# A change to a kernel

A Trainium2 kernel in Tile. Each change is traced through the code before it is run; then its result is given, and at the end why.

## The inputs

From the reference program:

~~~python
D_MODEL = 1024
BATCH = 1
SEQ = 1024
DEPTH = 1
CHUNK = 64
N_MEM = 256
EPS = 1e-6
ROPE_THETA = 10000.0
NEG = -1e30
A_HEADS = 4
A_DK = 64
A_DV = 2 * A_DK
A_QK_W = A_HEADS * 2 * A_DK
A_WIDTH = A_HEADS * A_DV
Q_BLOCK = 128
B_HEADS = 8
B_DH = 64
B_WIDTH = B_HEADS * B_DH
B_LEFT_CHUNKS = 8
B_MAX_REL = 256
X_HEADS = 4
X_DH = D_MODEL // X_HEADS
D_FF = -(-(8 * D_MODEL) // (3 * 256)) * 256
OFF_QA = 0
OFF_KA = OFF_QA + A_QK_W
OFF_VA = OFF_KA + A_QK_W
OFF_QB = OFF_VA + A_WIDTH
OFF_KB = OFF_QB + B_WIDTH
OFF_VB = OFF_KB + B_WIDTH
OFF_GA = OFF_VB + B_WIDTH
OFF_GB = OFF_GA + D_MODEL
IN_COLS = OFF_GB + D_MODEL
kernel_name = "hybrid_diffattn_chunkband_memxattn_swiglu"
_drawn_inputs = setup_inputs
def setup_inputs(seed: int = 0) -> dict:
    key = jax.random.key(seed)
    ks = jax.random.split(key, 24)
    nrm = lambda k, shape, sc: jax.random.normal(k, shape, jnp.float32) * sc
    gain = lambda k, shape: 1.0 + 0.05 * jax.random.normal(k, shape, jnp.float32)
    L = DEPTH
    return {
        "x": nrm(ks[0], (BATCH, SEQ, D_MODEL), 1.0),
        "mem": nrm(ks[1], (BATCH, N_MEM, D_MODEL), 1.0),
        "norm_mix_g": gain(ks[2], (L, D_MODEL)),
        "w_in": nrm(ks[3], (L, D_MODEL, IN_COLS), D_MODEL ** -0.5),
        "lam_q1": nrm(ks[4], (L, A_DK), 0.1),
        "lam_k1": nrm(ks[5], (L, A_DK), 0.1),
        "lam_q2": nrm(ks[6], (L, A_DK), 0.1),
        "lam_k2": nrm(ks[7], (L, A_DK), 0.1),
        "subln_g": gain(ks[8], (L, A_DV)),
        "rel_bias": nrm(ks[9], (L, B_HEADS, 2 * B_MAX_REL + 1), 0.1),
        "w_up_a": nrm(ks[10], (L, A_WIDTH, D_MODEL), A_WIDTH ** -0.5),
        "w_up_b": nrm(ks[11], (L, B_WIDTH, D_MODEL), B_WIDTH ** -0.5),
        "w_out": nrm(ks[12], (L, D_MODEL, D_MODEL), D_MODEL ** -0.5),
        "norm_cross_g": gain(ks[13], (L, D_MODEL)),
        "norm_mem_g": gain(ks[14], (L, D_MODEL)),
        "w_cq": nrm(ks[15], (L, D_MODEL, D_MODEL), D_MODEL ** -0.5),
        "w_ckv": nrm(ks[16], (L, D_MODEL, 2 * D_MODEL), D_MODEL ** -0.5),
        "w_co": nrm(ks[17], (L, D_MODEL, D_MODEL), D_MODEL ** -0.5),
        "norm_ffn_g": gain(ks[18], (L, D_MODEL)),
        "w_gate_up": nrm(ks[19], (L, D_MODEL, 2 * D_FF), D_MODEL ** -0.5),
        "w_down": nrm(ks[20], (L, D_FF, D_MODEL), D_FF ** -0.5),
        "norm_final_g": gain(ks[21], (D_MODEL,)),
    }
def setup_inputs(seed=0):
    import zlib
    import numpy as np
    out = dict(_drawn_inputs(seed))
    spreads = {}
    factors = {'lam_k1': 4.019,
     'lam_q2': 4.261,
     'rel_bias': 8.0,
     'norm_cross_g': 8.0,
     'norm_mem_g': 7.287,
     'norm_ffn_g': 8.0}
    for name, (base, spread) in spreads.items():
        noise = np.random.default_rng([zlib.crc32(name.encode()), seed]).standard_normal(out[name].shape)
        drawn = base * np.exp(spread * noise) if base else spread * noise
        out[name] = __import__('jax').numpy.asarray(drawn.astype(out[name].dtype))
    for name, factor in factors.items():
        out[name] = (out[name] * factor).astype(out[name].dtype)
    return out
~~~

## The kernel

This version passes the check below. Parts that the changes do not touch are left out, as marked.

~~~python
from contextlib import ExitStack
import numpy as np
import concourse.bass as bass
import concourse.tile as tile
from concourse import mybir
from concourse.masks import make_identity
F32 = mybir.dt.float32
F32R = mybir.dt.float32r
BF16 = mybir.dt.bfloat16
AF = mybir.ActivationFunctionType
ALU = mybir.AluOpType
AX = mybir.AxisListType
P = 128
S = 1024
D = 1024
NT = S // P
KT = D // P
HALF = 512
NMEM = 256
DFF = 2816
FT = DFF // P
# ... lines 22 to 28 stand in the diff
BW = (0.5, 0.9, 1.3, 1.3)
def build(tc, x, mem, wqk, wv, wg, wup, wout, wcq, wck, wcv, wco, wgu, wdn,
          bias, lamv, subln_g, g_mix, g_cross, g_mem, g_ffn, g_final, rope, out):
    nc = tc.nc
    pe, act, dve, pool, sp = nc.tensor, nc.scalar, nc.vector, nc.gpsimd, nc.sync
# ... lines 34 to 45 stand in the diff
    pool.memset(mhalf, -0.5)
    def acc_tile():
        return psum.tile([P, HALF], F32, name="acc", tag="acc", bufs=2)
    def big_tile():
        return psum.tile([P, 2, HALF], F32, name="s", tag="s", bufs=2)
    def tr_tile():
        return psum.tile([P, HALF], F32, name="tr", tag="tr", bufs=1)
    def av_tile():
        return psum.tile([P, HALF], F32, name="av", tag="av", bufs=1)
    def t1_tile(shape):
        return t1p.tile(shape, F32R, name="t1", tag="t1")
    def split(hi, lo, src, hi_eng, lo_eng):
        if hi_eng is act:
            act.copy(out=hi, in_=src)
        elif hi_eng is dve:
            dve.tensor_copy(out=hi, in_=src)
# ... lines 62 to 72 stand in the diff
        n = len(terms)
        for i, (lh, ll, rh, rl) in enumerate(terms):
            pe.matmul(acc, lh, rh, start=(i == 0), stop=False)
            pe.matmul(acc, ll, rh, start=False, stop=False)
            pe.matmul(acc, lh, rl, start=False, stop=(i == n - 1))
    def rstd_of(ss, n):
        ms = sm.tile([P, 1], F32, name="ms")
        pool.tensor_scalar(out=ms, in0=ss, scalar1=1.0 / n, scalar2=EPS, op0=ALU.mult, op1=ALU.add)
        r = sm.tile([P, 1], F32, name="rstd")
        pool.tensor_tensor(out=r, in0=ms, in1=mhalf, op=ALU.pow)
        return r
    def rms(xt, gbc, dst):
        ss = sm.tile([P, 1], F32, name="ss")
        act.activation(dst, xt, AF.Square, accum_out=ss)
        r = rstd_of(ss, D)
        dve.scalar_tensor_tensor(out=dst, in0=xt, scalar=r, in1=gbc, op0=ALU.mult, op1=ALU.mult)
    def norm_T(xt, gbc, xn, dst_of):
        rms(xt, gbc, xn)
        to_T(xn, dst_of)
    def to_T(xn, dst_of):
        for g in range(2):
            ps = (tr_tile if g == 0 else av_tile)()
# ... lines 95 to 109 stand in the diff
            h, o = divmod(tt, 4)
            return [self.t[k // 4, h, s][:, k % 4, o * P:(o + 1) * P] for s in range(2)]
    def proj_T(acc, w, src, h):
        prod(acc, [(w[:, 0, k * P:(k + 1) * P], w[:, 1, k * P:(k + 1) * P], *src.mov(k, h)) for k in range(KT)])
# ... lines 114 to 120 stand in the diff
            self.ahead = []
        def add(self, *jobs):
            self.q.extend(jobs)
        def first(self, *jobs):
            i = 1 if self.q and self.q[0].gen is not None else 0
            self.q[i:i] = jobs
        def step(self):
            j = self.q[0]
            if j.gen is None:
# ... lines 130 to 135 left out
            except StopIteration:
                j.done = True
                self.q.pop(0)
                return 0.0
        def fill(self, us):
            while us > 0 and self.q:
                us -= self.step()
        def need(self, *jobs):
            for j in jobs:
                while not j.done:
                    self.step()
        def drain(self):
            while self.q:
                self.step()
    class Job:
        def __init__(self, ws, fn):
            self.ws, self.fn, self.gen, self.done = ws, fn, None, False
# ... lines 153 to 156 left out
    class Units:
        def __init__(self, *srcs, hi_eng=act):
            self.srcs, self.t, self.hi_eng = srcs, None, hi_eng
# ... lines 160 to 171 left out
    feed = Feed()
    stage = []
    hT = HT(t1_tile)
    with tc.tile_pool(name="at", bufs=1, reuse_waits="tile") as at:
        stage[:] = [lambda: at.tile([P, HALF], F32, name="gst", tag="gst", bufs=2)]
        def v_jobs(g, nh, dv):
            ws = Units(wv[2 * g], wv[2 * g + 1], hi_eng=pool if g == 0 else act)
            vt = []
            def run(tt):
                def go(w):
                    if tt % 2 == 0:
                        vt.append(at.tile([P, 2, HALF], F32R, name="v", tag="v", bufs=4))
# ... lines 184 to 187 left out
                    dst = vt[tt // 2][:, tt % 2].rearrange("p (h s d) -> p s h d", s=2, d=dv)
# ... lines 189 to 199 left out
        class QK:
            def __init__(self, iq, ik, is_a):
                self.k = None
                self.q = {}
                uk, uq = Units(wqk[ik]), Units(wqk[iq])
                self.jobs = [Job(u, self.go(wh, h, is_a)) for h in range(2) for wh, u in (("k", uk), ("q", uq))]
            def go(self, which, h, is_a):
                def run(w):
                    acc = acc_tile()
                    yield from projT_steps(acc, w[0], hT, h)
                    hs = slice(h * HALF, (h + 1) * HALF)
# ... lines 211 to 219 left out
                    if is_a:
                        z = at.tile([P, HALF], F32, name="r1", tag="r1", bufs=2)
                        act.activation(z, acc, AF.Copy, scale=sc)
                        for b in range(4):
                            src, dst = b * 32, (b ^ 1) * 32
# ... lines 225 to 239 left out
            def scores(self, s, c, b, k0, nk):
# ... lines 241 to 244 left out
                for j in range(nb):
                    ks = self.k[:, c, k0 + j * w:k0 + (j + 1) * w]
# ... lines 247 to 249 left out
        class UnitA:
            def __init__(self, h, b, qk, v, vj):
                self.h, self.b, self.qk, self.v = h, b, qk, v
                self.pre_s = qk.jobs[:2] if b < 4 else qk.jobs
                self.pre_t = vj[:b + 1]
                self.weight = W0 + W1 * (b + 1) / 8
# ... lines 256 to 258 left out
                p = self.p = at.tile([P, 2, S], F32, name="pp", tag="pa", bufs=2)
# ... lines 260 to 275 left out
            def tr(self, k0):
# ... lines 277 to 281 left out
                pt = self.pt = at.tile([P, 2, HALF], F32R, name="pt", tag="pt", bufs=2)
# ... lines 283 to 314 left out
        class UnitB:
            def __init__(self, pair, c, j, qk, v, vj):
                self.pair, self.c, self.j, self.qk, self.v = pair, c, j, qk, v
                self.pre_s = qk.jobs[:2] if j < 2 else qk.jobs
                self.pre_t = vj[:2 * j + 2]
                self.weight = BW[j]
            def s(self):
# ... lines 322 to 329 left out
                pp = at.tile([P, 2, 640], F32, name="pb", tag="pa", bufs=2)
# ... lines 331 to 348 left out
            def tr(self, kt):
                j, ps = self.j, self.ps
                tr = tr_tile()
                pt = at.tile([P, 2, HALF], F32R, name="pt", tag="pt", bufs=2)
# ... lines 353 to 360 left out
                lo, hi = cells[0] * P, (cells[-1] + 1) * P
# ... lines 362 to 403 left out
        gbc = at.tile([P, D], F32, name="gbc", tag="yt", bufs=1)
        for tt in range(NT):
# ... lines 406 to 416 left out
        sp.dma_start(out=lv.rearrange("p a b -> p (a b)"), in_=lamv.partition_broadcast(P))
# ... lines 418 to 426 left out
        sp.dma_start(out=g08, in_=subln_g.partition_broadcast(P))
        pool.tensor_scalar(out=g08, in0=g08, scalar1=1.0 - LAM_INIT, scalar2=0.0, op0=ALU.mult, op1=ALU.add)
        cs = at.tile([P, 2, S], F32, name="cs", tag="cs", bufs=1)
        sp.dma_start(out=cs, in_=rope.rearrange("a p t -> p a t"))
# ... lines 431 to 437 left out
        def flush():
            nonlocal pend
            if pend:
                un, g, pt = pend
# ... lines 442 to 446 left out
        def ends(age):
            while ended and step - ended[0][0] >= age:
                ended.pop(0)[1].end()
        for n, (hi, u) in enumerate(flat):
            if u is heads[hi][0] and hi < 7:
                feed.first(*qks[hi + 1].jobs)
            if n + 1 < len(flat):
                nx = flat[n + 1][1]
                feed.need(*nx.pre_s)
                nx.s()
            if u is heads[hi][0] and hi % 2 == 0 and hi > 0:
                flush()
                feed.first(*vjs[hi // 2][0])
            gs = u.groups()
            for i, g in enumerate(gs):
                us = (FA if hi < 4 else FB) * u.weight / len(gs)
                step += 1
                feed.fill(us)
                ends(2)
                pt = u.tr(g)
                flush()
                if i == 0:
                    feed.need(*u.pre_t)
                pend = (u, g, pt)
# ... lines 471 to 525 stand in the diff
                for h in range(2):
                    hs = slice(h * HALF, (h + 1) * HALF)
                    prod(pp[:, h], [(w[:, 0, k * P:(k + 1) * P], w[:, 1, k * P:(k + 1) * P], ys[k][:, 0, hs], ys[k][:, 1, hs])
                                    for k in range(4 * i, 4 * i + 4)])
                dve.tensor_tensor(out=sg[i], in0=pp.rearrange("p a b -> p (a b)"), in1=sg[i], op=ALU.mult)
# ... lines 531 to 542 stand in the diff
            cnt[0] += 1
            return alt[cnt[0] % len(alt)]()
        def out_steps(sta, ws, n, cc, tt):
            acc = out_acc()
            yield from prod_steps(acc, [(*sta(k, tt), ws[k // 2][:, 0, (k % 2) * HALF:(k % 2 + 1) * HALF],
                                         ws[k // 2][:, 1, (k % 2) * HALF:(k % 2 + 1) * HALF]) for k in range(n)], 0.65)
            xr = xrow(tt)[:, cc * HALF:(cc + 1) * HALF]
            dve.tensor_tensor(out=xr, in0=xr, in1=acc, op=ALU.add)
        def add_out(*a):
            for _ in out_steps(*a):
                pass
# ... lines 554 to 570 stand in the diff
                split(kT[0][:, c], kT[1][:, c], acc[:, :NMEM], act, dve)
            return Job(Units(wck[c]), go)
        vps = {}
        def cv_job(cc, kg):
            def go(w):
# ... lines 576 to 582 stand in the diff
                    for i in range(2):
                        k = kg * 2 + i
                        lh, ll = (mT[s][:, k, mt * P:(mt + 1) * P] for s in range(2))
                        rh, rl = (w[:, s, i * HALF:(i + 1) * HALF] for s in range(2))
                        pe.matmul(pp[:, mt], lh, rh, start=(k == 0), stop=False)
                        pe.matmul(pp[:, mt], ll, rh, start=False, stop=False)
                        pe.matmul(pp[:, mt], lh, rl, start=False, stop=(k == KT - 1))
# ... lines 590 to 597 stand in the diff
                ws = [unit(wout[cc * 4 + kh * 2 + i]) for i in range(2)]
                if kh == 1 and cc == 0:
# ... lines 600 to 606 stand in the diff
                    add_out(lambda k, t: [mg[kh * 4 + k][:, s, t * P:(t + 1) * P] for s in range(2)], ws, 4, cc, tt)
                    if kh == 1 and cc == 1:
                        xn[tt] = row_tile()
                        rms(xrow(tt), gbc, xn[tt])
                        feed.fill(2.6)
                        if tt:
                            to_T(xn[tt - 1], h2.dst(tt - 1))
        feed.add(*(cv_job(cc, kg) for cc in range(2) for kg in range(4)))
        feed.fill(5)
        to_T(xn[NT - 1], h2.dst(NT - 1))
        feed.drain()
        qs, os_ = {}, {}
# ... lines 619 to 625 stand in the diff
                act.activation(q[:, 0, dt], acc, AF.Copy, scale=0.0625)
                dve.scalar_tensor_tensor(out=q[:, 1, dt], in0=acc, scalar=0.0625, in1=q[:, 0, dt].bitcast(F32),
                                         op0=ALU.mult, op1=ALU.subtract)
            return Job(Units(wcq[h * 2 + dt]), go)
        def o_sta(h):
            return lambda k, t: [os_[h + k // 2, t // 4][:, s, k % 2, (t % 4) * P:(t % 4 + 1) * P] for s in range(2)]
        def co_job(h, cc):
            def go(w):
                for tt in range(NT):
                    yield from out_steps(o_sta(h), w, 2, cc, tt)
            return Job(Units(wco[h * 2 + cc]), go)
        class UnitX:
            def __init__(self, h, hh):
                self.h, self.hh = h, hh
            def s(self):
                h, q = self.h, qs[self.h, self.hh]
                s = big_tile()
                sq = s.rearrange("p a (b m) -> p (a b) m", m=NMEM)
                for i in range(4):
                    ts = slice(i * P, (i + 1) * P)
# ... lines 646 to 652 stand in the diff
                rs = sm.tile([P, 4], F32, name="rs4")
                dve.reciprocal(rs, sums)
                for i in range(4):
# ... lines 656 to 668 stand in the diff
                for dt in range(2):
                    av = av_tile()
                    c0 = h * 256 + dt * P
                    prod(av, [(vm[0][:, kt, c0:c0 + P], vm[1][:, kt, c0:c0 + P], pts[kt][:, 0], pts[kt][:, 1]) for kt in range(2)])
                    split(o[:, 0, dt], o[:, 1, dt], av, act, dve)
                    feed.fill(1.3)
        alt[:] = [acc_tile]
        Q = {(h, hh): [q_job(h, hh, dt) for dt in range(2)] for h in range(4) for hh in range(2)}
        W = {h: [co_job(h, cc) for cc in range(2)] for h in range(2)}
        feed.add(*Q[0, 0])
        feed.drain()
        todo = []
        hq = {}
        def norms(n):
            while len(todo) > n:
                t, xn = todo.pop(0)
                half, o = divmod(t, 4)
                for g in range(2):
                    ps = (tr_tile if g == 0 else av_tile)()
# ... lines 688 to 699 stand in the diff
                    yield from out_steps(o_sta(2), w, 4, cc, tt)
                    if cc == 1:
# ... lines 702 to 708 stand in the diff
            return Job(Units(wco[4 + cc], wco[6 + cc]), go)
        for h in range(4):
            u0, u1 = UnitX(h, 0), UnitX(h, 1)
            u0.s()
            if 0 < h < 3:
                feed.add(*W[h - 1])
            feed.add(*Q[h, 1])
            feed.fill(26 if 0 < h < 3 else 6)
            if 0 < h < 3:
                feed.need(*W[h - 1])
            u0.t()
            feed.need(*Q[h, 1])
            u1.s()
            if h < 3:
                feed.add(*Q[h + 1, 0])
                feed.fill(6)
            else:
                feed.add(last_job(0, 0))
                feed.fill(8)
            u1.t()
            feed.drain()
# ... lines 730 to 736 stand in the diff
        norms(0)
        psctx.close()
        ff.run()
    ctx.close()
class FeedForward:
# ... lines 742 to 819 stand in the diff
            first = n in ff.FIRST
            if first:
# ... lines 822 to 835 stand in the diff
                if n in (1, 6, 5):
                    ff.act.copy(out=r, in_=acc)
                else:
                    ff.dve.tensor_tensor(out=r, in0=r, in1=acc, op=ALU.add)
    class Tile2:
# ... lines 841 to 846 stand in the diff
            p.read(n)
            g, u, ff = self.g, self.u, self.ff
            act, dve, pool, sp = ff.act, ff.dve, ff.pool, ff.sp
            if p is g:
                if n == 1:
                    self.down_weights()
                elif n == 7:
                    act.activation(g.r[1][:, 1], g.r[1][:, 1], AF.Silu)
                elif n == 3:
                    act.activation(g.r[0], g.r[0], AF.Silu)
                elif n == 4:
# ... lines 858 to 889 stand in the diff
                q = self.items[min(k, len(self.items) - 1)][1]
# ... lines 891 to 900 stand in the diff
                self.items += t.items(ns)
        self.loaded = []
        self.mov_early()
        for i in range(AHEAD):
# ... lines 905 to 939 stand in the diff
            make(i)
        xs = []
        sf = self.cst.tile([P, NT, 2], F32, name="sf")
        bks = {}
        fin = []
        def finish(row, o):
            for c in range(2):
                self.tc.keep_in_program_order(dve.scalar_tensor_tensor(
                    out=o[:, c], in0=xs[row][:, c], scalar=sf[:, row, 1:2], in1=gbc[:, c], op0=ALU.mult, op1=ALU.mult))
                sp.dma_start(out=self.out[row * P:(row + 1) * P, c * HALF:(c + 1) * HALF], in_=o[:, c])
        for i, (n, j) in enumerate(steps):
# ... lines 951 to 961 stand in the diff
            if first and j == 0:
                bks[b] = [self.bank() for _ in range(4)]
            hi, lo = ops.pop(i)
            for tt in range(4):
                ts = slice(tt * P, (tt + 1) * P)
                self.prod(bks[b][tt], (hi[:, 0, ts], lo[:, 0, ts]), (hi[:, 1], lo[:, 1]), first and j == 0,
                          j == FT // 2 - 1, not first)
            if j < FT // 2 - 1:
                continue
            for tt in range(4):
                half, c = {1: (0, 0), 2: (0, 0), 6: (0, 1), 5: (1, 1), 7: (1, 1), 3: (0, 1), 4: (1, 0)}[n]
# ... lines 973 to 979 stand in the diff
                    pool.tensor_tensor(out=s1, in0=s0, in1=s1, op=ALU.add)
                    pool.tensor_scalar(out=s1, in0=s1, scalar1=1.0 / D, scalar2=EPS, op0=ALU.mult, op1=ALU.add)
                    pool.tensor_tensor(out=s1, in0=s1, in1=self.mhalf, op=ALU.pow)
                    fin.append((row, o))
                    if tt:
                        finish(*fin[-2])
                    if tt == 3:
                        finish(*fin[-1])
def _cols(w, n=128):
    k, c = w.shape
    return np.ascontiguousarray(w.reshape(k // P, P, c // n, n).transpose(2, 1, 0, 3).reshape(c // n, P, -1))
def _rows(w):
    k, c = w.shape
    return np.ascontiguousarray(w.reshape(k // 256, 2, P, c // HALF, HALF).transpose(3, 0, 2, 1, 4).reshape(-1, P, D))
def _rope():
    pw = (10000.0 ** (np.arange(0, 64, 2) / 64)).astype(np.float32)
    inv = np.float32(1.0) / pw
    ang = (np.arange(S, dtype=np.float32)[:, None] * inv[None, :]).astype(np.float64)
    c, s = np.cos(ang).T.astype(np.float32), np.sin(ang).T.astype(np.float32)
    return np.ascontiguousarray(np.stack([np.concatenate([c, c, c, c]), np.concatenate([-s, s, -s, s])]))
def kernel(**inputs):
    import concourse.bacc as _bacc
    from concourse.bass_utils import run_bass_kernel_spmd as _run
    a = {k: np.asarray(v) for k, v in inputs.items()}
# ... lines 1004 to 1029 left out
    args = [nc.dram_tensor(k, v.shape, F32, kind="ExternalInput").ap() for k, v in arrays.items()]
    args.append(nc.dram_tensor("out_0_dram", (S, D), F32, kind="ExternalOutput").ap())
# ... lines 1032 to 1035 left out
~~~

## The check

Each version is built for the chip and then run in the instruction-level simulator with its race detector on. The run must end, and the outputs must be finite and agree with the reference within bounds. A version can fail by a data race, a semaphore race, a deadlock, NaN or inf, wrong values, a read of memory that it has not written, or a refusal by the build. The simulator fills memory that was never written with NaN and refuses most reads of bytes that still belong to an earlier tile. Tile gives a tile its slot at its first write; tiles of one tag take their slots in the order in which the code first writes them, while other ready work may be reordered; a deadlock over slots is found when the kernel is built. The race detector takes semaphore waits and drains, with what follows from them, as order. Queue order serves between TensorE's matmuls and transposes, except in the row-tile case below; on another engine it does not order a compute instruction's write after an earlier compute instruction's read, whatever the distance. It also counts as data races, when nothing orders them, two engines on one PSUM bank and 32-partition quadrant, reads included; two matmuls from different row tiles of one tiling mode into one bank and quadrant; and two Pool instructions in which different Q7 cores both read or both write the same 16 partitions, the cores being counted from each operand's start partition. A wait on an engine's compute instruction covers its earlier compute instructions. Most reads of SBUF or PSUM bytes last written under another tensor's name are refused, padding included.

## Change 1, to the kernel above

~~~diff
--- before.py
+++ after.py
@@ -22,7 +22,6 @@
 EPS = 1e-6
 NEG = -1e30
 LAM_INIT = 0.2
-NC = 50
 AHEAD = 4
 LAG = 1
 F0, FA, FB, W0, W1 = 3, 5.5, 3.8, 0.3, 1.2
@@ -34,12 +33,11 @@
     ctx = ExitStack()
     cst = ctx.enter_context(tc.tile_pool(name="cst", bufs=1))
     sm = ctx.enter_context(tc.tile_pool(name="sm", bufs=4))
-    dram = ctx.enter_context(tc.tile_pool(name="dr", bufs=1, space=bass.MemoryType.DRAM))
+    wp = ctx.enter_context(tc.tile_pool(name="wp", bufs=2))
+    t1p = ctx.enter_context(tc.tile_pool(name="t1", bufs=8))
     psctx = ExitStack()
     psum = psctx.enter_context(tc.tile_pool(name="ps", bufs=1, space=bass.MemoryType.PSUM))
-    early = ExitStack()
-    wp = early.enter_context(tc.tile_pool(name="wp", bufs=2))
-    t1p = early.enter_context(tc.tile_pool(name="t1", bufs=8))
+    dram = ctx.enter_context(tc.tile_pool(name="dr", bufs=1, space=bass.MemoryType.DRAM))
     ident = cst.tile([P, P], F32, name="ident")
     make_identity(nc, ident)
     mhalf = cst.tile([P, 1], F32, name="mhalf")
@@ -62,11 +60,10 @@
         else:
             pool.tensor_scalar(out=hi, in0=src, scalar1=1.0, scalar2=0.0, op0=ALU.mult, op1=ALU.add)
         lo_eng.tensor_tensor(out=lo, in0=src, in1=hi.bitcast(F32), op=ALU.subtract)
-    unit_tiles = [lambda: (wp.tile([P, D], F32, name="raw", tag="raw", bufs=2),
-                           wp.tile([P, 2, D], F32R, name="wsp", tag="wsp", bufs=3))]
     def unit(src, hi_eng=act):
-        raw, w = unit_tiles[0]()
+        raw = wp.tile([P, D], F32, name="raw", tag="raw", bufs=2)
         sp.dma_start(out=raw, in_=src)
+        w = wp.tile([P, 2, D], F32R, name="wsp", tag="wsp", bufs=3)
         split(w[:, 0], w[:, 1], raw, hi_eng, dve)
         return w
     def prod(acc, terms):
@@ -95,15 +92,15 @@
             for i in range(4):
                 k = g * 4 + i
                 pe.transpose(out=ps[:, i * P:(i + 1) * P], in_=xn[:, k * P:(k + 1) * P], identity=ident)
+            hi, lo = dst_of(g)
             v = ps.rearrange("p (a b) -> p a b", a=4)
-            for ks, hi, lo in dst_of(g):
-                split(hi, lo, v[:, ks], act, dve)
+            split(hi, lo, v, act, dve)
     class HT:
         def __init__(self, mk):
             self.t = {(g, h, s): mk([P, 4, HALF]) for h in range(2) for g in range(2) for s in range(2)}
         def dst(self, tt):
             h, o = divmod(tt, 4)
-            return lambda g: [(slice(0, 4), *(self.t[g, h, s][:, :, o * P:(o + 1) * P] for s in range(2)))]
+            return lambda g: tuple(self.t[g, h, s][:, :, o * P:(o + 1) * P] for s in range(2))
         def mov(self, k, h):
             return [self.t[k // 4, h, s][:, k % 4, :] for s in range(2)]
         def sta(self, k, tt):
@@ -114,7 +111,7 @@
     ya_d = [dram.tile([P, S], F32, name=f"ya{i}") for i in range(4)]
     yb_d = [dram.tile([P, S], F32, name=f"yb{i}") for i in range(4)]
     sg_d = [dram.tile([P, S], F32, name=f"sg{i}") for i in range(16)]
-    x_d = [dram.tile([P, D], F32, name=f"xd{i}") for i in range(NT)]
+    x_d = [dram.tile([P, 2, D], F32, name=f"xd{i}") for i in range(4)]
     class Feed:
         def __init__(self):
             self.q = []
@@ -471,55 +468,33 @@
         flush()
         feed.fill(2)
         ends(0)
-        feed.drain()
-    early.close()
     with tc.tile_pool(name="late", bufs=1, reuse_waits="tile") as lt:
-        def c_tile(shape, dt=F32, name="c"):
-            return lt.tile(shape, dt, name=name, tag="c", bufs=NC)
-        class Two:
-            def __init__(self, shape, name):
-                self.t = [c_tile(shape, F32R, name) for _ in range(2)]
-            def __getitem__(self, key):
-                return self.t[key[1]][(key[0], *key[2:])]
-        class Rows:
-            def __init__(self, n, shape, name):
-                self.per = shape[1]
-                self.t = [c_tile(shape, F32R, name) for _ in range(n // self.per)]
-            def __getitem__(self, key):
-                p, k, *rest = key
-                if isinstance(k, slice):
-                    i = k.start % self.per
-                    return self.t[k.start // self.per][(p, slice(i, i + k.stop - k.start), *rest)]
-                return self.t[k // self.per][(p, k % self.per, *rest)]
-        class HT2(HT):
-            def __init__(self):
-                self.t = {(g, h, s): Rows(4, [P, 2, HALF], "h2") for h in range(2) for g in range(2) for s in range(2)}
-            def dst(self, tt):
-                h, o = divmod(tt, 4)
-                return lambda g: [(ks, *(self.t[g, h, s][:, ks, o * P:(o + 1) * P] for s in range(2)))
-                                  for ks in (slice(0, 2), slice(2, 4))]
-        unit_tiles[0] = lambda: (c_tile([P, D], name="raw"), Two([P, D], "wsp"))
+        def t2_tile(shape):
+            return lt.tile(shape, F32R, name="t2", tag="t2", bufs=8)
+        stage[:] = [lambda: lt.tile([P, HALF], F32, name="gst", tag="xs", bufs=4)]
         def row_tile(name="xn"):
-            return c_tile([P, D], name=name)
+            return lt.tile([P, D], F32, name=name, tag="xn", bufs=3)
         def gain_tile(g):
             t = row_tile("gbc")
             sp.dma_start(out=t, in_=g.partition_broadcast(P))
             return t
         ys = []
         for src in ya_d + yb_d:
-            y = Two([P, S], "y")
+            y = t2_tile([P, 2, S])
             raw = y[:, 1].bitcast(F32)
             sp.dma_start(out=raw, in_=src)
             split(y[:, 0], y[:, 1], raw, act, dve)
             ys.append(y)
+        feed.drain()
         mg = []
         for c in range(8):
             w = unit(wup[c])
-            sg = [c_tile([P, S], name="sgt") for _ in range(2)]
+            sgt = lt.tile([P, 2, S], F32, name="sgt", tag="xs", bufs=4)
+            sg = [sgt[:, 0], sgt[:, 1]]
             for i in range(2):
                 sp.dma_start(out=sg[i], in_=sg_d[8 * i + c])
                 act.activation(sg[i], sg[i], AF.Sigmoid)
-            m = Two([P, S], "m")
+            m = t1_tile([P, 2, S])
             mg.append(m)
             for i in range(2):
                 pp = big_tile()
@@ -531,12 +506,12 @@
             pool.tensor_tensor(out=sg[0], in0=sg[0], in1=sg[1], op=ALU.add)
             split(m[:, 0], m[:, 1], sg[0], act, dve)
         xs = []
-        for tt in range(NT):
-            t = row_tile("xs")
-            sp.dma_start(out=t, in_=x[tt * P:(tt + 1) * P, :])
+        for i in range(4):
+            t = lt.tile([P, 2, D], F32, name="xs", tag="xs", bufs=4)
+            sp.dma_start(out=t, in_=x[i * 256:(i + 1) * 256, :].rearrange("(a p) d -> p a d", p=P))
             xs.append(t)
         def xrow(tt):
-            return xs[tt]
+            return xs[tt // 2][:, tt % 2]
         alt = [lambda: big_tile()[:, 0]]
         cnt = [0]
         def out_acc():
@@ -554,17 +529,16 @@
         mT, kT, vm = [], [], []
         def mem_norm():
             gm = gain_tile(g_mem)
-            mT.extend(Rows(8, [P, 4, NMEM], "mT") for _ in range(2))
+            mT.extend(t1_tile([P, 8, NMEM]) for _ in range(2))
             for mt in range(2):
                 t = row_tile("memt")
                 sp.dma_start(out=t, in_=mem[mt * P:(mt + 1) * P, :])
-                norm_T(t, gm, row_tile(), lambda g: [
-                    (slice(0, 4), *(mT[s][:, g * 4:(g + 1) * 4, mt * P:(mt + 1) * P] for s in range(2)))])
+                norm_T(t, gm, row_tile(), lambda g: tuple(mT[s][:, g * 4:(g + 1) * 4, mt * P:(mt + 1) * P] for s in range(2)))
         def ck_job(c):
             def go(w):
                 w = w[0]
                 if c == 0:
-                    kT.extend(Rows(8, [P, 4, NMEM], "kT") for _ in range(2))
+                    kT.extend(t1_tile([P, 8, NMEM]) for _ in range(2))
                 acc = acc_tile()
                 yield from prod_steps(acc[:, :NMEM], [(w[:, 0, k * P:(k + 1) * P], w[:, 1, k * P:(k + 1) * P], mT[0][:, k], mT[1][:, k])
                                                       for k in range(KT)], 0.33)
@@ -576,7 +550,7 @@
                 w = w[0]
                 if kg == 0:
                     if cc == 0:
-                        vm.extend(Rows(2, [P, 1, D], "vm") for _ in range(2))
+                        vm.extend(t1_tile([P, 2, D]) for _ in range(2))
                     vps[cc] = big_tile()
                 pp = vps[cc]
                 for mt in range(2):
@@ -590,8 +564,7 @@
                         yield 0.65
                 if kg == 3:
                     hs = slice(cc * HALF, (cc + 1) * HALF)
-                    for mt in range(2):
-                        split(vm[0][:, mt, hs], vm[1][:, mt, hs], pp[:, mt], act, dve)
+                    split(vm[0][:, :, hs], vm[1][:, :, hs], pp, act, dve)
             return Job(Units(wcv[cc * 4 + kg]), go)
         for kh in range(2):
             for cc in range(2):
@@ -600,7 +573,7 @@
                     mem_norm()
                 if kh == 1 and cc == 1:
                     gbc = gain_tile(g_cross)
-                    h2 = HT2()
+                    h2 = HT(t2_tile)
                     feed.add(*(ck_job(c) for c in range(8)))
                 xn = {}
                 for tt in range(NT):
@@ -619,7 +592,7 @@
         def q_job(h, hh, dt):
             def go(w):
                 if dt == 0:
-                    qs[h, hh] = Two([P, 2, HALF], "q")
+                    qs[h, hh] = t1_tile([P, 2, 2, HALF])
                 q = qs[h, hh]
                 acc = acc_tile()
                 yield from projT_steps(acc, w[0], h2, hh)
@@ -646,7 +619,7 @@
                     prod(sq[:, i], [(q[:, 0, dt, ts], q[:, 1, dt, ts], kT[0][:, h * 2 + dt], kT[1][:, h * 2 + dt]) for dt in range(2)])
                 mx = sm.tile([P, 4], F32, name="mx4")
                 dve.tensor_reduce(out=mx, in_=sq, axis=AX.X, op=ALU.max, negate=True)
-                p = self.p = c_tile([P, 4, NMEM], name="pc")
+                p = self.p = lt.tile([P, 4, NMEM], F32, name="pc", tag="xn", bufs=3)
                 sums = sm.tile([P, 4], F32, name="sum4")
                 for i in range(4):
                     act.activation(p[:, i], sq[:, i], AF.Exp, bias=mx[:, i:i + 1], accum_out=sums[:, i:i + 1])
@@ -656,13 +629,13 @@
                     pool.tensor_scalar(out=p[:, i], in0=p[:, i], scalar1=rs[:, i:i + 1], scalar2=0.0, op0=ALU.mult, op1=ALU.add)
             def t(self):
                 h, p = self.h, self.p
-                o = os_[h, self.hh] = Two([P, 2, HALF], "o")
+                o = os_[h, self.hh] = t1_tile([P, 2, 2, HALF])
                 pts = []
                 for kt in range(2):
                     tr = tr_tile()
                     for i in range(4):
                         pe.transpose(out=tr[:, i * P:(i + 1) * P], in_=p[:, i, kt * P:(kt + 1) * P], identity=ident)
-                    pt = c_tile([P, 2, HALF], F32R, "ptc")
+                    pt = lt.tile([P, 2, HALF], F32R, name="ptc", tag="xn", bufs=3)
                     split(pt[:, 0], pt[:, 1], tr, act, dve)
                     pts.append(pt)
                     feed.fill(1.3)
@@ -688,12 +661,10 @@
                     for i in range(4):
                         k = g * 4 + i
                         pe.transpose(out=ps[:, i * P:(i + 1) * P], in_=xn[:, k * P:(k + 1) * P], identity=ident)
-                    for i in range(2):
-                        if o == 0:
-                            hq[g * 4 + i * 2, half] = c_tile([P, 2, HALF], name="hq")
-                        (act.copy if i == 0 else dve.tensor_copy)(
-                            out=hq[g * 4 + i * 2, half][:, :, o * P:(o + 1) * P],
-                            in_=ps[:, i * 256:(i + 1) * 256].rearrange("p (a b) -> p a b", a=2))
+                    if o == 0:
+                        hq[g, half] = lt.tile([P, 4, HALF], F32, name="hq", tag="t2", bufs=8)
+                    (act.copy if g == 0 else dve.tensor_copy)(
+                        out=hq[g, half][:, :, o * P:(o + 1) * P], in_=ps.rearrange("p (a b) -> p a b", a=4))
         def last_job(hh, cc):
             def go(w):
                 for tt in range(hh * 4, hh * 4 + 4):
@@ -702,7 +673,8 @@
                         norms(1)
                         xn = row_tile()
                         rms(xrow(tt), gbc, xn)
-                        sp.dma_start(out=x_d[tt], in_=xrow(tt))
+                        if tt % 2:
+                            sp.dma_start(out=x_d[tt // 2], in_=xs[tt // 2])
                         todo.append((tt, xn))
                     else:
                         norms(0)
@@ -730,7 +702,16 @@
         gbc = gain_tile(g_ffn)
         feed.add(last_job(0, 1), last_job(1, 0))
         feed.drain()
-        ff = FeedForward(tc, c_tile, cst, sm, dram, hq, x_d, wgu, wdn, g_final, mhalf, out)
+        tiles = {
+            "hidden": lambda name, n: t1p.tile([P, 2, 2, HALF], F32R, name=name, tag="t1") if n in (5, 6, 7, 3) else
+            lt.tile([P, 2, 2, HALF], F32R, name=name, tag="t2", bufs=8),
+            "combo": lambda name: wp.tile([P, 2, 2, HALF], F32R, name=name, tag="wsp", bufs=3),
+            "pair": lambda name: lt.tile([P, 2, D], F32, name=name, tag="xs", bufs=4),
+            "four": lambda name: lt.tile([P, 4, HALF], F32, name=name, tag="t2", bufs=8),
+            "row": lambda name: lt.tile([P, 2, HALF], F32, name=name, tag="xn", bufs=3),
+            "sum": lambda name: wp.tile([P, 2, HALF], F32, name=name, tag="raw", bufs=2),
+        }
+        ff = FeedForward(tc, tiles, cst, dram, hq, x_d, wgu, wdn, g_final, mhalf, out)
         ff.before()
         feed.add(last_job(1, 1))
         feed.drain()
@@ -742,78 +723,74 @@
     ORDER = (1, 2, 6, 5, 7, 3, 4)
     BANK = {1: "a", 6: "a", 7: "a", 4: "a", 2: "d", 5: "c", 3: "c"}
     FIRST = (1, 2, 5)
-    def __init__(self, tc, c_tile, cst, sm, dram, hq, x_d, wgu, wdn, g_final, mhalf, out):
-        self.tc, self.c_tile, self.cst, self.sm = tc, c_tile, cst, sm
+    def __init__(self, tc, tiles, cst, dram, hq, x_d, wgu, wdn, g_final, mhalf, out):
+        self.tc, self.tiles, self.cst = tc, tiles, cst
         self.hq, self.x_d, self.wgu, self.wdn = hq, x_d, wgu, wdn
         self.g_final, self.mhalf, self.out = g_final, mhalf, out
         nc = tc.nc
         self.pe, self.act, self.dve, self.pool, self.sp = nc.tensor, nc.scalar, nc.vector, nc.gpsimd, nc.sync
-        self.a_d = [[dram.tile([P, 2, HALF], F32, name=f"ad{j}_{i}") for i in range(4)] for j in range(FT // 2)]
-        self.w_d = [[dram.tile([P, 2, HALF], F32, name=f"wd{j}_{i}") for i in range(2)] for j in range(FT // 2)]
+        self.a_d, self.s_d, self.w_d = ([dram.tile([P, 4, HALF], F32, name=f"{n}{j}") for j in range(FT // 2)]
+                                        for n in ("ad", "sd", "wd"))
         self.T = {}
-    def raw_tile(self, name="fr"):
-        return self.c_tile([P, 2, HALF], name=name)
-    def split_tile(self, name):
-        return self.c_tile([P, 2, HALF], F32R, name)
     def bank(self):
         return self.fps.tile([P, HALF], F32, name="bk", tag="bk", bufs=8)
-    def split(self, dst, src):
-        self.act.copy(out=dst[:, 0], in_=src)
-        self.dve.tensor_tensor(out=dst[:, 1], in0=src, in1=dst[:, 0].bitcast(F32), op=ALU.subtract)
+    def split(self, hi, lo, src):
+        self.act.copy(out=hi, in_=src)
+        self.dve.tensor_tensor(out=lo, in0=src, in1=hi.bitcast(F32), op=ALU.subtract)
     def prod(self, acc, l, r, start, stop, onto):
         mm = self.pe.matmul
         mm(acc, l[0], r[0], start=start, stop=False, skip_group_check=onto)
         mm(acc, l[1], r[0], start=False, stop=False, skip_group_check=onto)
         mm(acc, l[0], r[1], start=False, stop=stop, skip_group_check=onto)
     def quad(self, k, half):
-        return self.hq[k // 2 * 2, half][:, k % 2]
+        return self.hq[k // 4, half][:, k % 4:k % 4 + 2]
     def put(self, n, i, src):
-        self.T[n, i] = self.split_tile("T")
-        self.split(self.T[n, i], src)
+        t = self.T[n, i] = self.tiles["hidden"]("T", n)
+        self.split(t[:, 0], t[:, 1], src)
     def mov_early(self):
-        for i in range(4):
+        for i in (0, 2):
             self.put(1, i, self.quad(i, 0))
-        for i in range(4):
+        for i in (0, 2):
             self.put(2, i, self.quad(i + 4, 0))
     def mov_late(self):
         dve, pool, sub, quad = self.dve, self.pool, ALU.subtract, self.quad
-        for i in range(4):
+        for i in (0, 2):
             b11, b12, b22 = quad(i, 0), quad(i, 1), quad(i + 4, 1)
             dve.tensor_tensor(out=b11, in0=b12, in1=b11, op=sub)
-            pool.tensor_tensor(out=b12, in0=b22, in1=b12, op=sub)
             self.put(5, i, b11)
             dve.tensor_tensor(out=b11, in0=b22, in1=b11, op=sub)
             self.put(6, i, b11)
-        for i in range(4):
+            pool.tensor_tensor(out=b12, in0=b22, in1=b12, op=sub)
+        for i in (0, 2):
             b21 = quad(i + 4, 0)
             pool.tensor_tensor(out=b21, in0=b21, in1=quad(i, 0), op=sub)
             self.put(7, i, quad(i, 1))
-        for i in range(4):
+        for i in (0, 2):
             self.put(3, i, quad(i + 4, 1))
-        for i in range(4):
+        for i in (0, 2):
             self.put(4, i, quad(i + 4, 0))
     class Pair:
         def __init__(self, ff, f):
             self.ff, self.f = ff, f
         def load(self):
-            self.raw = [self.ff.raw_tile() for _ in range(2)]
+            self.raw = self.ff.tiles["pair"]("fr")
             for i in range(2):
-                self.ff.sp.dma_start(out=self.raw[i], in_=self.ff.wgu[self.f + i].rearrange("p (a b) -> p a b", a=2))
+                self.ff.sp.dma_start(out=self.raw[:, i], in_=self.ff.wgu[self.f + i])
             self.bk = {}
             self.w = {}
-        def make(self, n):
-            (a11, a12), (a21, a22) = ([r[:, 0], r[:, 1]] for r in self.raw)
+        def make(self, n, w, s1):
+            (a11, a12), (a21, a22) = ([self.raw[:, i, :HALF], self.raw[:, i, HALF:]] for i in range(2))
             pool, sub = self.ff.pool, ALU.subtract
             if n == 6:
-                self.s1 = self.ff.raw_tile("s1")[:, 0]
-                pool.tensor_tensor(out=self.s1, in0=a21, in1=a22, op=ALU.add)
+                self.s1 = s1
+                pool.tensor_tensor(out=s1, in0=a21, in1=a22, op=ALU.add)
                 pool.tensor_tensor(out=a21, in0=a11, in1=a21, op=sub)
-                pool.tensor_tensor(out=a11, in0=self.s1, in1=a11, op=sub)
+                pool.tensor_tensor(out=a11, in0=s1, in1=a11, op=sub)
             if n == 3:
                 pool.tensor_tensor(out=a12, in0=a12, in1=a11, op=sub)
             src = {1: a11, 2: a12, 6: a11, 7: a21, 3: a12, 4: a22}[n] if n != 5 else self.s1
-            w = self.w[n] = self.ff.split_tile("w")
-            self.ff.split(w, src)
+            self.w[n] = w
+            self.ff.split(w[:, 0], w[:, 1], src)
         def mm(self, n):
             ff = self.ff
             b = ff.BANK[n]
@@ -822,14 +799,16 @@
                 self.bk[b] = ff.bank()
             w = self.w[n]
             for i in range(4):
-                t = ff.T[n, i]
-                ff.prod(self.bk[b], [w[:, s, i * P:(i + 1) * P] for s in range(2)], [t[:, 0], t[:, 1]],
+                t = ff.T[n, i // 2 * 2]
+                ff.prod(self.bk[b], [w[:, s, i * P:(i + 1) * P] for s in range(2)], [t[:, s, i % 2] for s in range(2)],
                         first and i == 0, i == 3, not first)
         def read(self, n):
             ff = self.ff
             acc = self.bk[ff.BANK[n]]
             if n == 1:
-                self.r = [ff.raw_tile("r") for _ in range(2)]
+                self.r = [ff.tiles["sum" if self.f >= FT else "row"]("r"), None]
+            elif n == 5:
+                self.r[1] = ff.tiles["row"]("r")
             to = {1: (0, 0), 2: (0, 0), 6: (0, 1), 3: (0, 1), 5: (1, 1), 7: (1, 1)}.get(n)
             if to:
                 r = self.r[to[0]][:, to[1]]
@@ -841,6 +820,14 @@
         def __init__(self, ff, f):
             self.ff, self.f = ff, f
             self.g, self.u = ff.Pair(ff, f), ff.Pair(ff, FT + f)
+            self.w = {}
+        def make(self, p, n):
+            o = 0 if p is self.g else 1
+            if o == 0:
+                self.w[n] = self.ff.tiles["combo"]("w")
+                if n == 6:
+                    self.s1 = self.ff.tiles["sum"]("s1")
+            p.make(n, self.w[n][:, o], self.s1[:, o] if n == 6 else None)
         def items(self, ns):
             return [(self, p, n) for n in ns for p in (self.g, self.u)]
         def after(self, p, n):
@@ -858,32 +845,30 @@
                     act.activation(g.r[1][:, 0], g.bk["a"], AF.Silu)
             elif n == 3:
                 pool.tensor_tensor(out=g.r[0], in0=g.r[0], in1=u.r[0], op=ALU.mult)
-                sp.dma_start(out=ff.a_d[self.f // 2][0], in_=g.r[0])
+                sp.dma_start(out=ff.a_d[self.f // 2][:, 0:2], in_=g.r[0])
             elif n == 4:
                 pool.tensor_tensor(out=g.r[1][:, 1], in0=g.r[1][:, 1], in1=u.r[1][:, 1], op=ALU.mult)
                 dve.tensor_tensor(out=g.r[1][:, 0], in0=u.bk["a"], in1=g.r[1][:, 0], op=ALU.mult)
-                sp.dma_start(out=ff.a_d[self.f // 2][1], in_=g.r[1])
-                s12, s34 = ff.raw_tile("s12"), ff.raw_tile("s34")
+                sp.dma_start(out=ff.a_d[self.f // 2][:, 2:4], in_=g.r[1])
+                t = ff.tiles["four"]("s")
                 (a11, a21), (a12, a22) = ([r[:, 0], r[:, 1]] for r in g.r)
-                pool.tensor_tensor(out=s34[:, 0], in0=a11, in1=a21, op=ALU.subtract)
-                dve.tensor_tensor(out=s12[:, 0], in0=a21, in1=a22, op=ALU.add)
-                dve.tensor_tensor(out=s12[:, 1], in0=s12[:, 0], in1=a11, op=ALU.subtract)
-                dve.tensor_tensor(out=s34[:, 1], in0=a12, in1=s12[:, 1], op=ALU.subtract)
-                sp.dma_start(out=ff.a_d[self.f // 2][2], in_=s12)
-                sp.dma_start(out=ff.a_d[self.f // 2][3], in_=s34)
+                pool.tensor_tensor(out=t[:, 2], in0=a11, in1=a21, op=ALU.subtract)
+                dve.tensor_tensor(out=t[:, 0], in0=a21, in1=a22, op=ALU.add)
+                dve.tensor_tensor(out=t[:, 1], in0=t[:, 0], in1=a11, op=ALU.subtract)
+                dve.tensor_tensor(out=t[:, 3], in0=a12, in1=t[:, 1], op=ALU.subtract)
+                sp.dma_start(out=ff.s_d[self.f // 2], in_=t)
         def down_weights(self):
             ff, j = self.ff, self.f // 2
             pool, sp, sub = ff.pool, ff.sp, ALU.subtract
-            w = [ff.raw_tile("dw") for _ in range(2)]
+            w = ff.tiles["four"]("dw")
             for i in range(2):
-                sp.dma_start(out=w[i], in_=ff.wdn[i * (FT // 2) + j].rearrange("p (a b) -> p a b", a=2))
-            (b11, b21), (b12, b22) = ([t[:, 0], t[:, 1]] for t in w)
+                sp.dma_start(out=w[:, 2 * i:2 * i + 2], in_=ff.wdn[i * (FT // 2) + j].rearrange("p (a b) -> p a b", a=2))
+            b11, b21, b12, b22 = (w[:, i] for i in range(4))
             pool.tensor_tensor(out=b11, in0=b12, in1=b11, op=sub)
             pool.tensor_tensor(out=b12, in0=b22, in1=b12, op=sub)
             pool.tensor_tensor(out=b22, in0=b22, in1=b11, op=sub)
             pool.tensor_tensor(out=b21, in0=b21, in1=b22, op=sub)
-            for i in range(2):
-                sp.dma_start(out=ff.w_d[j][i], in_=w[i])
+            sp.dma_start(out=ff.w_d[j], in_=w)
     def make(self, i):
         if i < len(self.items):
             for k in (i, i + 4):
@@ -891,10 +876,10 @@
                 if q not in self.loaded:
                     q.load()
                     self.loaded.append(q)
-            _, p, n = self.items[i]
-            p.make(n)
+            t, p, n = self.items[i]
+            t.make(p, n)
     def before(self):
-        self.tiles = tiles = [self.Tile2(self, f) for f in range(0, FT, 2)]
+        tiles = [self.Tile2(self, f) for f in range(0, FT, 2)]
         self.items = []
         for ns, ts in ((self.ORDER[:2], tiles[:2]), (self.ORDER[2:], tiles[:2]), (self.ORDER, tiles[2:])):
             for t in ts:
@@ -905,35 +890,42 @@
             self.make(i)
     def run(self):
         with self.tc.tile_pool(name="fps", bufs=1, space=bass.MemoryType.PSUM, reuse_waits="tile") as self.fps:
+            later = []
             for i, (t, p, n) in enumerate(self.items):
                 if i == 1:
                     self.mov_late()
                 self.make(i + AHEAD)
                 p.mm(n)
-                t.after(p, n)
+                if i < 8 and t is self.items[4][0]:
+                    later.append((t, p, n))
+                else:
+                    t.after(p, n)
+                if n == 4 and p is t.u:
+                    while later:
+                        t, p, n = later.pop(0)
+                        t.after(p, n)
             self.down()
     def operands(self, n, j):
-        a, w, n2 = self.a_d[j], self.w_d[j], FT // 2
+        a, s, w, n2 = self.a_d[j], self.s_d[j], self.w_d[j], FT // 2
         lo, hi = slice(0, HALF), slice(HALF, D)
-        return {1: (a[0][:, 0], self.wdn[j][:, lo]), 2: (a[1][:, 0], self.wdn[j][:, hi]),
-                6: (a[2][:, 1], w[1][:, 1]), 5: (a[2][:, 0], w[0][:, 0]), 7: (a[3][:, 0], w[1][:, 0]),
-                3: (a[3][:, 1], self.wdn[n2 + j][:, hi]), 4: (a[1][:, 1], w[0][:, 1])}[n]
+        return {1: (a[:, 0], self.wdn[j][:, lo]), 2: (a[:, 2], self.wdn[j][:, hi]),
+                6: (s[:, 1], w[:, 3]), 5: (s[:, 0], w[:, 0]), 7: (s[:, 2], w[:, 2]),
+                3: (s[:, 3], self.wdn[n2 + j][:, hi]), 4: (a[:, 3], w[:, 1])}[n]
     def down(self):
         act, dve, pool, sp = self.act, self.dve, self.pool, self.sp
         steps = [(n, j) for n in self.ORDER for j in range(FT // 2)]
         raws, ops = {}, {}
         def load(i):
             if i < len(steps):
-                raws[i] = self.raw_tile("dr")
+                raws[i] = self.tiles["four"]("dr")[:, 0:2]
                 for o, src in enumerate(self.operands(*steps[i])):
                     sp.dma_start(out=raws[i][:, o], in_=src)
         def make(i):
             if i < len(steps):
-                hi, lo = self.split_tile("dh"), self.split_tile("dl")
-                act.copy(out=hi, in_=raws[i])
-                dve.tensor_tensor(out=lo, in0=raws[i], in1=hi.bitcast(F32), op=ALU.subtract)
-                ops[i] = hi, lo
-        LOADS, MADE = 8, 3
+                t = self.tiles["combo"]("do")
+                self.split(t[:, 0], t[:, 1], raws[i])
+                ops[i] = t[:, 0], t[:, 1]
+        LOADS, MADE = 8, 2
         for i in range(LOADS):
             load(i)
         for i in range(MADE):
@@ -951,11 +943,11 @@
             load(i + LOADS)
             make(i + MADE)
             if i == 4:
-                for tt in range(NT):
-                    t = self.raw_tile("xr")
-                    sp.dma_start(out=t, in_=self.x_d[tt].rearrange("p (a b) -> p a b", a=2))
-                    xs.append(t)
-                gbc = self.raw_tile("gbc")
+                for x_d in self.x_d:
+                    t = self.tiles["pair"]("xr")
+                    sp.dma_start(out=t, in_=x_d)
+                    xs += [t[:, k].rearrange("p (a b) -> p a b", a=2) for k in range(2)]
+                gbc = self.tiles["row"]("gbc")
                 sp.dma_start(out=gbc, in_=self.g_final.partition_broadcast(P).rearrange("p (a b) -> p a b", a=2))
             b = "a" if self.BANK[n] == "a" else "c"
             first = n in self.FIRST
@@ -973,7 +965,7 @@
                 row = half * 4 + tt
                 dve.tensor_tensor(out=xs[row][:, c], in0=xs[row][:, c], in1=bks[b][tt], op=ALU.add)
                 if n in (3, 4):
-                    o = self.raw_tile("fin")
+                    o = self.tiles["row"]("fin")
                     for cc in range(2):
                         act.activation(o[:, cc], xs[row][:, cc], AF.Square, accum_out=sf[:, row, cc:cc + 1])
                     s0, s1 = sf[:, row, 0:1], sf[:, row, 1:2]
~~~

### Trace

1. The hunks, in order.
 - `NC` goes. `wp` and `t1p` now live in `ctx` for the whole kernel, and `early.close()` goes.
 - `unit` takes "raw" (2 slots) and "wsp" (3 slots) everywhere.
 - `to_T` and `HT.dst` split four k tiles at once. `x_d` becomes 4 tensors of [P,2,D].
 - The late pool loses tag "c" (50 × 4 KiB) and gains "t2" (8), "xs" (4) and "xn" (3). `m`, `mT`, `kT`, `vm`, `q` and `o` move to "t1" (8). `feed.drain()` moves behind the `ys` loads.
 - `hq` becomes 4 tiles of [P,4,HALF] in t2. `xs` is 4 tiles of two rows each.
 - `FeedForward` takes tiles from a dict: hidden → t1/t2, combo → wsp, pair → xs, four → t2, row → xn, sum → raw. `T` covers two k tiles. One combo holds the weights of g and u.
 - `a_d`, `s_d` and `w_d` are reshaped and `operands` re-indexed. `later` defers the `after` of the second tile. In `down`, `MADE` is 2.

2. Space. raw 2×4096 = 8192, wsp 3×8192 = 24576, t1 8×8192 = 65536, t2 65536, xs 32768, xn 3×4096 = 12288. The sum is 208896 bytes. The Trainium skill gives about 208 KiB usable, so about 4,000 bytes remain. Printed small tiles: ident 512, mhalf about 32, sf 64; sm has ms, rstd, ss, mx4, sum4, rs4 at 4 slots of about 32 bytes, 768. That is about 1.4 KiB. The other small tiles stand in lines left out, so the total cannot be closed; what is printed fits.

3. Layout of `to_T`. `v` is [P,4,128] and `self.t[g,h,s][:, :, o*P:(o+1)*P]` is [P,4,128]. The `mT` slices match as well. Closed.

4. t1 counts. `hT` has 8 tiles, then `mg` has 8; the gate jobs that read `hT` are emitted by `feed.drain()` before the first `m`. `mT` (2) comes at kh=1, after `mg[0..3]` had its last readers in kh=0; `kT` (2) takes the other two. `vm` comes after the loops, when `mg[4..7]` is finished. Closed.

5. `operands`. `a_d[:, 0:2]` holds a11, a21 and `[:, 2:4]` holds a12, a22. Entry 1 reads a[:,0] = a11, entry 2 reads a[:,2] = a12, entry 4 reads a[:,3] = a22. The old s12 is now s[:,0:2] and s34 is s[:,2:4]: 6→1, 5→0, 7→2, 3→3. `w_d` holds b11, b21, b12, b22; the old w[1][:,1] is index 3, w[1][:,0] is 2, w[0][:,1] is 1. All agree.

6. t2 counts in the feed-forward part. `hq` 4 + T[1] 2 + T[2] 2 = 8. Next in the tag come `dw` of the first tile (i = 0), then T[4,0] and T[4,2] in `mov_late`. `hq[0,0]` is free after the `b21` subtractions, `hq[0,1]` after `put(7, ...)`, `hq[1,1]` after `put(3, ...)`. These need only t1 slots, where T[5], T[6], T[7], T[3] are 8 tiles. Three slots serve three requests. Closed.

7. xn and raw counts. A tile has g.r[0], g.r[1] and u.r[1] in xn, three slots, with u.r[0] and s1 in raw, two slots. The second tile's reads wait in `later` until n == 4 of the first, when its rows are done. Its bank "a" is read there, before its own n = 6 accumulates onto it. PSUM: a and d for g and u of two tiles are 8 banks; c takes the d banks already read. Closed.

8. `before()` against xs. `items[0..3]` are tile 0: (g,1), (u,1), (g,2), (u,2); `items[4]` is (tile 1, g, 1). `make(i)` runs `for k in (i, i + 4)`. Trip i=0 loads tile0.g, then tile1.g. Trip i=1 loads tile0.u, then tile1.u. Each load is one "pair" tile in tag xs with `bufs=4`. Who holds those slots? The four `xs` tiles of x, rows tt = 0..7 in pairs. `last_job(0, 1)` finished rows 0 to 3 and stored `x_d[0]` and `x_d[1]`, so two slots can be freed. `xs[2]` and `xs[3]` are still needed by `last_job(1, 1)`, which is added only after `ff.before()`: it adds to `xrow(tt)` for tt = 4..7 and stores them. So tile0.g and tile1.g get slots, while tile0.u, the third, has to wait for `last_job(1, 1)` on tt = 4 and 5.

9. What does `last_job(1, 1)` need? `Units(wco[4 + cc], wco[6 + cc])` gives `wco[5]` and `wco[7]`, two wsp tiles. `out_steps(o_sta(2), w, 4, cc, tt)` reads `ws[k // 2]` for k = 0..3, so both are live together from the first row to tt = 7. The body of `Units` is left out, but the job is built after `before()`, so its weights come later in the wsp order than anything in `before()`.

10. What holds wsp then? `make(0)` creates the combo for n=1 and writes its g half from tile0.g, which has a slot. `make(2)` creates the combo for n=2 and writes its g half from the same raw tile. The order of first writes in wsp is combo n=1, combo n=2, w0, w1. With 3 slots, w1 must wait for one of the other three.

11. Can a combo be given up early? Ready work may be reordered, so could the `mm` on item 0 from `run()` move ahead? It reads only the g half. The combo is released after `mm` on item 1, which reads `self.w[n][:, 1]`, written by `make(1)` out of tile0.u. The second combo likewise needs item 3, tile0.u again. tile0.u has no slot until `xs[2]` or `xs[3]` is released (step 8). Whether the `fps` banks become available early does not matter for this.

12. Can w0 be given up? It is read for k = 0, 1 of every tt up to 7, while tt = 4 already needs w1. Could tile1.g give its xs slot to tile0.u? It is read by its `make` at n = 1 and again later for n = 2 and on, into wsp tiles that come after w1. No.

13. The cycle: w1 waits for a combo; the combo waits for its u products; these wait for the load of tile0.u; that waits for `xs[2]`; its last uses are in `last_job(1, 1)`, which waits for w1. Before the change, 50 shared slots of one tag took this position; now two small tags wait on each other.

14. Remaining places. In `down`, `MADE` 2 gives three live combos for 3 slots, with the previous one read before the next is needed. T[1,2,4] hold six t2 slots up to the end of the gate/up products, which leaves two for `dw` and `s`; each is released by its store. Nothing earlier fails there.

15. Weighing. Data indices, layouts and the other tags close. The cycle of step 13 depends on no timing: tags are served in the order of first writes, and no reordering frees a slot. It is found when the kernel is built. An overflow of space is the only rival, and the printed sizes leave room. Forecast: a deadlock over the wsp and xs slots.

Verdict before the run: it deadlocks (chance of passing: 9 in 100).

### Result

The version deadlocked.

~~~text
DeadlockException: Deadlock detected!
Tile fr_10529 (needed by I-10530, InstDMACopy from kernel.py::778) is waiting for a slot of tag 'xs' of pool 'late' (bufs=4); all of that tag's slots are held by fr_10520, fr_10523, xs_7671, xs_7673.
Tile wsp_10549 (needed by I-10550, InstTensorCopy from kernel.py::57) is waiting for a slot of tag 'wsp' (without tag= or offset=, a tile's tag is its name) of pool 'wp' (bufs=3); all of that tag's slots are held by w_10526, w_10537, wsp_10544.
Tile acc_10597 (needed by I-10598, InstMatmult from kernel.py::163) is waiting for a slot of tag 'acc' (without tag= or offset=, a tile's tag is its name) of pool 'ps' (bufs=2); all of that tag's slots are held by acc_10552, acc_10574.
If the tiles on a line above must be live at the same time, raise bufs= for their tag or give some of them another tag.
  line 1024, in kernel: with tile.TileContext(nc) as tc:
~~~

## Trying a fix

Step 13 found it. fr_10529 is tile0.u behind fr_10520, fr_10523 and rows xs_7671, xs_7673; wsp_10549 is w1 behind combos w_10526, w_10537 and w0 wsp_10544. The acc line follows. `last_job(1, 1)` must precede `ff.before()`, which shared slots no longer cover.

~~~diff
--- before.py
+++ after.py
@@ -713,7 +713,7 @@
         }
         ff = FeedForward(tc, tiles, cst, dram, hq, x_d, wgu, wdn, g_final, mhalf, out)
-        ff.before()
         feed.add(last_job(1, 1))
         feed.drain()
+        ff.before()
         norms(0)
         psctx.close()
~~~

w0 and w1 now precede both combos in wsp, and every `xs` row has its last use before the loads of `fr`, so no wait points forward. In t2 the four `hq` and four early T tiles still make 8. The main risk is a second fault hidden in `run` or `down`, where the recounted slots of wsp, xn, raw and the banks just suffice. Chance of passing: 80 in 100.

The patched version passed the check.

The run confirms that building `last_job(1, 1)` before `ff.before()` removes the deadlock and that no further fault stops the check; the patched version was not run on a chip. The patch cures the fault for the check by reordering real first writes. It gives up issuing the early T splits and the first four `make` calls ahead of that job. A fourth wsp slot would take 8192 bytes, where step 2 leaves about 4,000.

## Why change 1 failed

The deciding rule is that tiles of one tag take their slots in the order of their first writes, and a slot comes free only after the last use of its tile: the two combos and w0 take the three wsp slots, and w1 has to wait for one of them. It comes from the stated check. Before the change these tiles drew on tag "c" with 50 slots, so the early split weights, the two weights of the job and the prefetched raw weights did not exhaust a small tag.

On a chip. The build stops while the instructions are being ordered, so no program exists and nothing reaches a chip.

The trace in hindsight. Steps 8 to 13 decided it, and the message names the holders they predicted. Step 9 worked around the left-out body of `Units` by using only where the job is created, and the wait of its second weight tile bears that out. Step 2's doubt over unseen small tiles is settled by the patched version, which keeps the same pools and passed. The slot counts of steps 6, 7 and 14 hold up there too: no deadlock appeared in `run` or `down`. The trace did not mention the acc wait, which is a consequence.

To carry over. When one large shared tag is divided into small tags, list for each stretch of prefetched work the order of first writes across all its tags, and look for a tile in one tag that is released only by work still waiting for a slot, in another tag or the same one, whose holders wait in turn for that tile.
